# A change to a kernel

A Trainium2 kernel in Tile. Each change is traced through the code before it is run; then its result is given, and at the end why.

## The inputs

From the reference program:

~~~python
D_MODEL = 1024
BATCH = 1
SEQ = 256
DEPTH = 2
HEAD_DIM = 64
MIX_WIDTH = D_MODEL
MOBA_HEADS = 6
MLSTM_HEADS = 4
SWA_Q_HEADS = 6
SWA_KV_HEADS = 2
MOBA_WIDTH = MOBA_HEADS * HEAD_DIM
MLSTM_WIDTH = MLSTM_HEADS * HEAD_DIM
SWA_Q_WIDTH = SWA_Q_HEADS * HEAD_DIM
SWA_KV_WIDTH = SWA_KV_HEADS * HEAD_DIM
MOBA_BLOCK = 256
MOBA_TOPK = 3
MOBA_Q_CHUNK = 64
MLSTM_CHUNK = 64
CONV_WIDTH = 4
SWA_WINDOW = 128
ROPE_THETA = 10000.0
D_FF = 4 * D_MODEL
NORM_EPS = 1e-6
IN_SPLITS = (MOBA_WIDTH, MOBA_WIDTH, MOBA_WIDTH, SWA_Q_WIDTH, SWA_KV_WIDTH, SWA_KV_WIDTH, 2 * MLSTM_WIDTH, MLSTM_WIDTH, MLSTM_WIDTH, MLSTM_HEADS, MLSTM_HEADS)
IN_WIDTH = sum(IN_SPLITS)
kernel_name = 'hybrid_moba_mlstm_swa_block'
_drawn_inputs = setup_inputs
def setup_inputs(seed: int = 0) -> dict:
    key = jax.random.key(seed)
    ks = jax.random.split(key, 17)
    f32 = jnp.float32
    def nrm(k, shape, scale):
        return jax.random.normal(k, shape, f32) * scale
    return {
        'x': nrm(ks[0], (BATCH, SEQ, D_MODEL), 1.0),
        'ln1': 1.0 + nrm(ks[1], (DEPTH, D_MODEL), 0.02),
        'w_in': nrm(ks[2], (DEPTH, D_MODEL, IN_WIDTH), D_MODEL ** -0.5),
        'conv_w': nrm(ks[3], (DEPTH, CONV_WIDTH, 2 * MLSTM_WIDTH), CONV_WIDTH ** -0.5),
        'conv_b': nrm(ks[4], (DEPTH, 2 * MLSTM_WIDTH), 0.02),
        'igate_b': nrm(ks[5], (DEPTH, MLSTM_HEADS), 0.1),
        'fgate_b': jnp.linspace(3.0, 6.0, MLSTM_HEADS, dtype=f32)[None] + nrm(ks[6], (DEPTH, MLSTM_HEADS), 0.1),
        'mlstm_norm': 1.0 + nrm(ks[7], (DEPTH, MLSTM_HEADS, HEAD_DIM), 0.02),
        'moba_q_norm': 1.0 + nrm(ks[8], (DEPTH, HEAD_DIM), 0.02),
        'moba_k_norm': 1.0 + nrm(ks[9], (DEPTH, HEAD_DIM), 0.02),
        'swa_q_norm': 1.0 + nrm(ks[10], (DEPTH, HEAD_DIM), 0.02),
        'swa_k_norm': 1.0 + nrm(ks[11], (DEPTH, HEAD_DIM), 0.02),
        'swa_sinks': nrm(ks[12], (DEPTH, SWA_Q_HEADS), 1.0),
        'w_out': nrm(ks[13], (DEPTH, MIX_WIDTH, D_MODEL), MIX_WIDTH ** -0.5),
        'ln2': 1.0 + nrm(ks[14], (DEPTH, D_MODEL), 0.02),
        'w_up': nrm(ks[15], (DEPTH, D_MODEL, D_FF), D_MODEL ** -0.5),
        'w_down': nrm(ks[16], (DEPTH, D_FF, D_MODEL), D_FF ** -0.5),
    }
def setup_inputs(seed=0):
    import zlib
    import numpy as np
    out = dict(_drawn_inputs(seed))
    spreads = {}
    factors = {'conv_b': 4.236,
     'igate_b': 64.0,
     'mlstm_norm': 4.718,
     'moba_q_norm': 8.0,
     'moba_k_norm': 8.0,
     'swa_q_norm': 8.0,
     'swa_k_norm': 8.0,
     'swa_sinks': 57.353}
    for name, (base, spread) in spreads.items():
        noise = np.random.default_rng([zlib.crc32(name.encode()), seed]).standard_normal(out[name].shape)
        drawn = base * np.exp(spread * noise) if base else spread * noise
        out[name] = __import__('jax').numpy.asarray(drawn.astype(out[name].dtype))
    for name, factor in factors.items():
        out[name] = (out[name] * factor).astype(out[name].dtype)
    return out
~~~

## The kernel

This version passes the check below.

~~~python
import logging
import math
from contextlib import ExitStack
import numpy as np
import concourse.bass as bass
import concourse.tile as tile
from concourse import mybir
from concourse._compat import with_exitstack
F32 = mybir.dt.float32
F32R = mybir.dt.float32r
BF16 = mybir.dt.bfloat16
I32 = mybir.dt.int32
AF = mybir.ActivationFunctionType
OP = mybir.AluOpType
AX = mybir.AxisListType
S = 256
D = 1024
DEPTH = 2
HD = 64
KC = D // 128
W_IN = 2824
FF = 4096
EPS = 1e-6
NEG = -1e30
UNIT = 1040
C_MQ, C_MK, C_MV, C_SQ, C_SK, C_XQK, C_XV = 0, 384, 768, 1152, 1536, 1792, 2304
@with_exitstack
def tile_hybrid_block(ctx: ExitStack, tc: tile.TileContext, x, ln1, w_in, conv_w, conv_b,
                      igate_b, fgate_b, mlstm_norm, moba_q_norm, moba_k_norm, swa_q_norm,
                      swa_k_norm, swa_sinks, w_out, ln2, w_up, w_down, rope, out):
    nc = tc.nc
    V, A, G, T = nc.vector, nc.scalar, nc.gpsimd, nc.tensor
    consts = ctx.enter_context(tc.tile_pool(name="consts", bufs=1))
    wpool = ctx.enter_context(tc.tile_pool(name="wpool", bufs=7))
    work = ctx.enter_context(tc.tile_pool(name="work", bufs=2))
    small = ctx.enter_context(tc.tile_pool(name="small", bufs=4))
    psum = ctx.enter_context(tc.tile_pool(name="psum", bufs=4, space=bass.MemoryType.PSUM))
    A.preload_act_table_set("natural_log_exp_and_others")
    def f32(ap):
        return ap.bitcast(F32)
    def bank(tag):
        return psum.tile([128, 512], F32, name=tag)
    def tmp():
        return work.tile([128, 512], F32, name="tmp", bufs=5)
    def split(hi, lo, src):
        A.activation(hi, src, AF.Copy)
        V.tensor_tensor(lo, src, f32(hi), op=OP.subtract)
    def bcast(src, n):
        return bass.AP(tensor=src.tensor, offset=src.offset, ap=[[0, 128], [1, n]])
    xs = consts.tile([128, 2, D], F32, name="xs")
    xv_ = x[0].rearrange("(b p) c -> p b c", p=128)
    nc.sync.dma_start(xs[:, 0], xv_[:, 0])
    class Unit:
        def __init__(self, src, kc0, nk, cols):
            self.kc0, self.nk, self.cols, self.src = kc0, nk, cols, src
            self.raw = None
        def load(self):
            n = self.nk * self.cols
            r = wpool.tile([128, UNIT], F32, name="raw", bufs=5)
            h = wpool.tile([128, UNIT], F32R, name="whi")
            l = wpool.tile([128, UNIT], F32R, name="wlo")
            shp = dict(k=self.nk)
            nc.sync.dma_start(r[:, :n].rearrange("p (k c) -> p k c", **shp), self.src)
            split(h[:, :n], l[:, :n], r[:, :n])
            self.hi = h[:, :n].rearrange("p (k c) -> p k c", **shp)
            self.lo = l[:, :n].rearrange("p (k c) -> p k c", **shp)
    def w_unit(w, c0, cols, kc0, nk):
        src = w[kc0 * 128:(kc0 + nk) * 128, c0:c0 + cols].rearrange("(k p) c -> p k c", p=128)
        return Unit(src, kc0, nk, cols)
    units = []
    plan = []
    for l in range(DEPTH):
        p = {}
        for key, c0, cols, cuts in (("g", C_XV, 520, 4), ("x", C_XQK, 512, 4),
                                    ("mq", C_MQ, 384, 4), ("mk", C_MK, 384, 4),
                                    ("mv", C_MV, 384, 4), ("sk", C_SK, 256, 2),
                                    ("sq", C_SQ, 384, 4)):
            nk = KC // cuts
            p[key] = [w_unit(w_in[l], c0, cols, i * nk, nk) for i in range(cuts)]
            units += p[key]
        p["o"] = [w_unit(w_out[l], 0, D, i, 1) for i in range(8)]
        units += p["o"]
        for j in range(FF // 512):
            p["up", j] = [w_unit(w_up[l], j * 512, 512, 2 * i, 2) for i in range(4)]
            p["dn", j] = [w_unit(w_down[l][j * 512:(j + 1) * 512], 0, D, i, 1) for i in range(4)]
        units += p["up", 0]
        for j in range(FF // 512):
            if j + 1 < FF // 512:
                units += p["up", j + 1]
            units += p["dn", j]
        plan.append(p)
    AHEAD = 6
    seen = [0]
    def need(us):
        last = max(units.index(u) for u in us)
        while seen[0] < min(len(units), last + 1 + AHEAD):
            units[seen[0]].load()
            seen[0] += 1
    def wk(us, kc):
        for u in us:
            if u.kc0 <= kc < u.kc0 + u.nk:
                return u.hi[:, kc - u.kc0], u.lo[:, kc - u.kc0]
    def load_upto(n):
        while seen[0] < min(len(units), n):
            units[seen[0]].load()
            seen[0] += 1
    g_rows = {}
    def load_g(which, l):
        t = work.tile([128, D], F32, name="grow", bufs=1)
        nc.sync.dma_start(t, bcast((ln1 if which == 1 else ln2)[l], D))
        g_rows[which, l] = t
    load_g(1, 0)
    nc.sync.dma_start(xs[:, 1], xv_[:, 1])
    load_upto(6)
    jp = consts.tile([128, 128], I32, name="jp")
    G.iota(jp, pattern=[[1, 128]], base=0, channel_multiplier=-1)
    ident = consts.tile([128, 128], F32, name="ident")
    V.tensor_scalar(ident, jp, 0.0, None, op0=OP.is_equal)
    identb = consts.tile([128, 128], BF16, name="identb")
    V.tensor_copy(identb, ident)
    eps_t = consts.tile([128, 1], F32, name="eps_t")
    V.memset(eps_t, EPS)
    mask_m = consts.tile([128, 384], BF16, name="mask_m")
    mask_s = consts.tile([128, 384], BF16, name="mask_s")
    mask_t = consts.tile([128, 128], BF16, name="mask_t")
    for m, c, op in ((mask_m, 0, OP.is_gt), (mask_m, 2, OP.is_gt), (mask_s, 0, OP.is_gt),
                     (mask_s, 1, OP.is_le), (mask_s, 2, OP.is_gt), (mask_t, 0, OP.is_lt)):
        V.tensor_scalar(m[:, c * 128:(c + 1) * 128], jp, 0.0, NEG, op0=op, op1=OP.mult)
    V.memset(mask_m[:, 128:256], 0.0)
    ones4 = consts.tile([4, S], F32, name="ones4")
    V.memset(ones4, 1.0)
    sel = consts.tile([36, 4, 128], F32R, name="sel")
    G.memset(f32(sel), 0.0)
    si = tmp().bitcast(I32)[0:36].rearrange("p (h c) -> p h c", h=4)
    G.iota(si, pattern=[[1, 4], [0, 128]], base=0, channel_multiplier=-1)
    V.tensor_scalar(sel[0:4], si[0:4], 0.0, None, op0=OP.is_equal)
    V.tensor_scalar(sel[32:36], si[32:36], -32.0, None, op0=OP.is_equal)
    nmx = consts.tile([36, 384], F32R, name="nmx")
    G.memset(f32(nmx), 0.0)
    rope_t = consts.tile([128, 2, 2, HD], F32, name="rope_t")
    nc.gpsimd.dma_start(rope_t, rope.rearrange("t (b p) c -> p t b c", p=128))
    class Layer:
        pass
    def load_small(l):
        L = Layer()
        q = nc.gpsimd
        gb = small.tile([128, 4, HD], F32, name="gb", bufs=1)
        for i, src in enumerate((moba_q_norm, moba_k_norm, swa_q_norm, swa_k_norm)):
            q.dma_start(gb[:, i], bcast(src[l], HD))
        cwr = small.tile([20, 128], F32, name="cwr", bufs=1)
        q.dma_start(cwr[0:16], conv_w[l].rearrange("t (b c) -> (t b) c", c=128))
        q.dma_start(cwr[16:20], conv_b[l].rearrange("(b c) -> b c", c=128))
        L.bi = small.tile([4, 1], F32, name="bi", bufs=1)
        q.dma_start(L.bi, igate_b[l][:, None])
        L.bf = small.tile([4, 1], F32, name="bf", bufs=1)
        q.dma_start(L.bf, fgate_b[l][:, None])
        L.mn = small.tile([128, 4, HD], F32, name="mn", bufs=1)
        q.dma_start(L.mn.rearrange("p h d -> p (h d)"),
                    bcast(mlstm_norm[l].rearrange("h d -> (h d)"), 256))
        L.sink = small.tile([128, 6], F32, name="sink", bufs=1)
        q.dma_start(L.sink, bcast(swa_sinks[l], 6))
        L.nsink = small.tile([128, 6], F32, name="nsink", bufs=1)
        G.tensor_scalar(L.nsink, L.sink, -1.0, None, op0=OP.mult)
        L.cg = small.tile([128, 4, 2, HD], F32, name="cg", bufs=1)
        L.sg = small.tile([128, 4, 2, HD], F32, name="sg", bufs=1)
        for i in range(4):
            for b in range(2):
                G.tensor_tensor(L.cg[:, i, b], rope_t[:, 0, b], gb[:, i], op=OP.mult)
                G.tensor_tensor(L.sg[:, i, b, 0:32], rope_t[:, 1, b, 0:32], gb[:, i, 32:64],
                                op=OP.mult)
                G.tensor_tensor(L.sg[:, i, b, 32:64], rope_t[:, 1, b, 32:64], gb[:, i, 0:32],
                                op=OP.mult)
        L.cwr = cwr
        return L
    def rsqrt(v, n, scale, post=1.0):
        w = small.tile([128, n], F32, name=f"rs_w{n}")
        V.tensor_scalar(w, v, scale, EPS, op0=OP.mult, op1=OP.add)
        y = small.tile([128, n], F32, name=f"rs_y{n}")
        A.activation(y, w, AF.Ln)
        A.activation(y, y, AF.Exp, scale=-0.5)
        t = small.tile([128, n], F32, name=f"rs_t{n}")
        V.tensor_tensor(t, y, y, op=OP.mult)
        V.tensor_tensor(t, t, w, op=OP.mult)
        V.tensor_scalar(t, t, -0.5 * post, 1.5 * post, op0=OP.mult, op1=OP.add)
        V.tensor_tensor(t, t, y, op=OP.mult)
        return t
    def norm_to_T(tb, which, l, hT, lT):
        g = g_rows[which, l]
        ss = small.tile([128, 2], F32, name="ss")
        for i in range(2):
            c = slice(i * 512, (i + 1) * 512)
            A.activation(tmp(), xs[:, tb, c], AF.Square, accum_out=ss[:, i:i + 1])
        s1 = small.tile([128, 1], F32, name="s1")
        V.tensor_tensor(s1, ss[:, 0:1], ss[:, 1:2], op=OP.add)
        r = rsqrt(s1, 1, 1.0 / D)
        for i in range(2):
            c = slice(i * 512, (i + 1) * 512)
            hn = tmp()
            V.scalar_tensor_tensor(hn, xs[:, tb, c], r, g[:, c], op0=OP.mult, op1=OP.mult)
            ps = bank("sm")
            for k in range(4):
                T.transpose(ps[:, k * 128:(k + 1) * 128], hn[:, k * 128:(k + 1) * 128], ident)
            pv = ps.rearrange("p (k c) -> p k c", k=4)
            ks = slice(i * 4, i * 4 + 4)
            ts = slice(tb * 128, tb * 128 + 128)
            split(hT[:, ks, ts], lT[:, ks, ts], pv)
    def three(ps, pairs, start=True, stop=True):
        n = len(pairs)
        for i, ((sh, sl), (mh, ml)) in enumerate(pairs):
            T.matmul(ps, sh, mh, start=start and i == 0, stop=False)
            T.matmul(ps, sh, ml, start=False, stop=False)
            T.matmul(ps, sl, mh, start=False, stop=stop and i == n - 1)
    def rope_norm(ps, nh, tb, L, gi, post, perm=None):
        n = nh * HD
        pv = ps.rearrange("p (h d) -> p h d", d=HD)
        sq = work.tile([128, 384], F32, name="rn_sq")
        A.activation(sq[:, :n], ps, AF.Square)
        ssq = small.tile([128, 6], F32, name="rn_ss")
        V.tensor_reduce(ssq[:, :nh], sq[:, :n].rearrange("p (h d) -> p h d", d=HD), AX.X, OP.add)
        r = rsqrt(ssq[:, :nh], nh, 1.0 / HD, post)
        qh = work.tile([128, 6, HD], F32, name="rn_q")[:, :nh]
        V.tensor_tensor(qh, pv, r[:, :, None].to_broadcast([128, nh, HD]), op=OP.mult)
        qs = work.tile([128, 6, HD], F32, name="rn_s")[:, :nh]
        for o, i in ((0, 32), (32, 0)):
            V.tensor_tensor(qs[:, :, o:o + 32], qh[:, :, i:i + 32],
                            L.sg[:, gi, tb, None, o:o + 32].to_broadcast([128, nh, 32]), op=OP.mult)
        V.tensor_tensor(qh, qh, L.cg[:, gi, tb, None, :].to_broadcast([128, nh, HD]), op=OP.mult)
        V.tensor_tensor(qh, qh, qs, op=OP.add)
        return qh.rearrange("p h d -> p (h d)")
    def to_T(src, n, dst):
        ps = bank("sm")
        for c in range(n):
            T.transpose(ps[:, c * 128:(c + 1) * 128], src[:, c * 128:(c + 1) * 128], ident)
        return ps
    def attention(qT, kT, vv, heads, mask, ys, sink=None, nsink=None):
        yps = None
        for h, qc, kc, base, kv in heads:
            b = slice(base, base + 64)
            ps = bank("sm")
            T.matmul(ps[:, 0:384], identb, mask, start=True, stop=False)
            T.matmul(ps[:, 0:128], qT[b, qc, 0:128], kT[b, kc, 0:128], start=False, stop=False)
            T.matmul(ps[:, 128:384], qT[b, qc, 128:256], kT[b, kc, 0:256], start=False, stop=True)
            nm = small.tile([128, 2], F32, name="at_nm")
            sm = small.tile([128, 2], F32, name="at_sm")
            p = work.tile([128, 384], F32, name="at_p", bufs=4)
            cuts = (slice(0, 128), slice(128, 384))
            for i, c in enumerate(cuts):
                V.tensor_reduce(nm[:, i:i + 1], ps[:, c], AX.X, OP.max, negate=True)
            if sink is not None:
                V.tensor_tensor(nm, nm, nsink[:, h:h + 1].to_broadcast([128, 2]), op=OP.min)
            for i, c in enumerate(cuts):
                A.activation(p[:, c], ps[:, c], AF.Exp, bias=nm[:, i:i + 1],
                             accum_out=sm[:, i:i + 1])
            if sink is not None:
                es = small.tile([128, 2], F32, name="at_es")
                A.activation(es, nm, AF.Exp, bias=sink[:, h:h + 1])
                V.tensor_tensor(sm, sm, es, op=OP.add)
            V.reciprocal(sm, sm)
            for i, c in enumerate(cuts):
                V.tensor_scalar(p[:, c], p[:, c], sm[:, i:i + 1], None, op0=OP.mult)
            pt = to_T(p, 3, None)
            pT = work.tile([128, 384], F32, name="at_pt", bufs=3)
            A.activation(pT, pt[:, 0:384], AF.Copy)
            if h % 2 == 0:
                yps = bank("sm")
            o = yps[(h % 2) * 64:(h % 2) * 64 + 64]
            d = slice(kv * HD, kv * HD + HD)
            T.matmul(o[:, 0:128], vv[0][:, d], pT[:, 0:128], start=True, stop=True)
            T.matmul(o[:, 128:256], vv[0][:, d], pT[:, 128:256], start=True, stop=False)
            T.matmul(o[:, 128:256], vv[1][:, d], pT[:, 256:384], start=False, stop=True)
            if h % 2 == 1:
                hi, lo = ys(h // 2)
                split(hi, lo, yps[:, 0:256])
    lay = load_small(0)
    for l in range(DEPTH):
        p = plan[l]
        L = lay
        hT = work.tile([128, KC, S], F32R, name="hT", bufs=1)
        lT = work.tile([128, KC, S], F32R, name="lT", bufs=1)
        def tok(kc, tb):
            ts = slice(tb * 128, tb * 128 + 128)
            return hT[:, kc, ts], lT[:, kc, ts]
        def proj(us, tb, c0, n, ps, view=None):
            pairs = []
            for kc in range(KC):
                h, lo = wk(us, kc)
                h, lo = h[:, c0:c0 + n], lo[:, c0:c0 + n]
                if view:
                    h, lo = view(h), view(lo)
                pairs.append((tok(kc, tb), (h, lo)))
            three(ps, pairs)
        yh = [None] * 4
        yl = [None] * 4
        def ytile(c):
            if yh[c // 2] is None:
                yh[c // 2] = work.tile([128, 2, S], F32R, name="fh", bufs=5)
                yl[c // 2] = work.tile([128, 2, S], F32R, name="fl", bufs=5)
            return yh[c // 2][:, c % 2], yl[c // 2][:, c % 2]
        norm_to_T(0, 1, l, hT, lT)
        need(p["g"])
        pg = {}
        for tb in range(2):
            if tb == 1:
                norm_to_T(1, 1, l, hT, lT)
            for i, (c0, n) in enumerate(((256, 264), (0, 256))):
                pg[tb, i] = bank("acc")
                proj(p["g"], tb, c0, n, pg[tb, i][:, :n])
        load_g(2, l)
        cw = small.tile([128, 20], F32, name="cw", bufs=1)
        cps = bank("sm")
        T.transpose(cps[:, 0:20], L.cwr, ident[0:20, 0:20])
        V.tensor_copy(cw, cps[:, 0:20])
        sig, vaug = [], []
        gps = bank("sm")
        for tb in range(2):
            gt = small.tile([128, 8], F32, name="gt")
            V.tensor_copy(gt, pg[tb, 0][:, 256:264])
            for i in range(2):
                c = i * 256 + tb * 128
                T.transpose(gps[0:4, c:c + 128], gt[:, i * 4:i * 4 + 4], ident)
            sg = work.tile([128, 256], F32, name="sig")
            A.activation(sg, pg[tb, 0][:, 0:256], AF.Exp, scale=-1.0)
            V.tensor_scalar(sg, sg, 1.0, None, op0=OP.add)
            V.reciprocal(sg, sg)
            sig.append(sg)
            va = work.tile([128, 4, 65], F32, name="vaug")
            G.memset(va[:, :, 64:65], 1.0)
            A.activation(va[:, :, 0:64], pg[tb, 1][:, 0:256].rearrange("p (h d) -> p h d", d=HD),
                         AF.Copy)
            vaug.append(va)
        def row(name):
            return work.tile([4, S], F32, name=name, bufs=1)
        fx, na, Bc, Gs, Ms = (row(n) for n in ("fx", "na", "Bc", "Gs", "Ms"))
        V.tensor_scalar(fx, gps[0:4, 256:512], L.bf, None, op0=OP.add)
        V.scalar_tensor_tensor(na, fx, -1.0, fx, op0=OP.mult, op1=OP.min)
        A.activation(na, na, AF.Exp)
        A.activation(na, na, AF.Ln, bias=1.0)
        V.scalar_tensor_tensor(fx, fx, 0.0, na, op0=OP.min, op1=OP.subtract)
        V.tensor_tensor_scan(Bc, ones4, fx, 0.0, OP.mult, OP.add)
        V.scalar_tensor_tensor(Gs, gps[0:4, 0:256], L.bi, Bc, op0=OP.add, op1=OP.subtract)
        V.tensor_tensor_scan(Ms, Gs, Gs, 0.0, OP.max, OP.max)
        V.tensor_scalar(nmx[0:4, 0:256], Ms, -1.0, None, op0=OP.mult)
        V.scalar_tensor_tensor(nmx[32:36, 0:256], Ms, -1.0, f32(nmx[0:4, 0:256]),
                               op0=OP.mult, op1=OP.subtract)
        V.tensor_copy(nmx[:, 256:384], f32(nmx[:, 128:256]))
        V.scalar_tensor_tensor(Bc, Bc, -1.0, Ms, op0=OP.mult, op1=OP.subtract)
        gcp = bank("sm")
        for tb in range(2):
            ts = slice(tb * 128, tb * 128 + 128)
            T.transpose(gcp[:, tb * 4:tb * 4 + 4], Gs[:, ts], ident[0:4, 0:4])
            T.transpose(gcp[:, 8 + tb * 4:12 + tb * 4], Bc[:, ts], ident[0:4, 0:4])
        gcol = small.tile([128, 2, 4], F32, name="gcol", bufs=1)
        ecol = small.tile([128, 2, 4], F32, name="ecol", bufs=1)
        V.tensor_copy(gcol.rearrange("p a b -> p (a b)"), gcp[:, 0:8])
        A.activation(ecol.rearrange("p a b -> p (a b)"), gcp[:, 8:16], AF.Exp)
        need(p["x"])
        lqk = work.tile([128, 4, S], F32, name="lqk", bufs=1)
        for half in range(2):
            ps = bank("acc")
            for i in range(2):
                cb = half * 2 + i
                pairs = []
                for kc in range(KC):
                    h, lo = wk(p["x"], kc)
                    cs = slice(cb * 128, cb * 128 + 128)
                    pairs.append(((h[:, cs], lo[:, cs]), (hT[:, kc], lT[:, kc])))
                three(ps[:, i * 256:(i + 1) * 256], pairs)
            z = tmp().rearrange("p (a b) -> p a b", a=2)
            for i in range(2):
                cb = half * 2 + i
                pc = ps[:, i * 256:(i + 1) * 256]
                V.tensor_scalar(z[:, i], pc, cw[:, 12 + cb:13 + cb], cw[:, 16 + cb:17 + cb],
                                op0=OP.mult, op1=OP.add)
                for j in range(1, 4):
                    V.scalar_tensor_tensor(z[:, i, j:], pc[:, :S - j],
                                           cw[:, (3 - j) * 4 + cb:(3 - j) * 4 + cb + 1], z[:, i, j:],
                                           op0=OP.mult, op1=OP.add)
            e = tmp().rearrange("p (a b) -> p a b", a=2)
            A.activation(e, z, AF.Exp, scale=-1.0)
            V.tensor_scalar(e, e, 1.0, None, op0=OP.add)
            V.reciprocal(e, e)
            V.tensor_tensor(lqk[:, half * 2:half * 2 + 2], z, e, op=OP.mult)
        nps = [bank("sm") for _ in range(2)]
        for h in range(4):
            b = slice((h % 2) * 64, (h % 2) * 64 + 64)
            qT, kT = lqk[b, h // 2], lqk[b, 2 + h // 2]
            wps = bank("sm")
            T.matmul(wps[:, 0:384], sel[:, h], nmx, start=True, stop=False)
            T.matmul(wps[:, 0:128], identb, mask_t, start=False, stop=False)
            T.matmul(wps[:, 256:384], identb, mask_t, start=False, stop=True)
            w = work.tile([128, 384], F32, name="at_p", bufs=4)
            A.activation(w[:, 0:256], wps[:, 0:256], AF.Exp, bias=gcol[:, 0, h:h + 1])
            A.activation(w[:, 256:384], wps[:, 256:384], AF.Exp, bias=gcol[:, 1, h:h + 1])
            sps = bank("sm")
            T.matmul(sps[:, 0:256], kT[:, 0:128], qT[:, 0:256], start=True, stop=True)
            T.matmul(sps[:, 256:384], kT[:, 128:256], qT[:, 128:256], start=True, stop=True)
            V.scalar_tensor_tensor(w, sps[:, 0:384], HD ** -0.5, w, op0=OP.mult, op1=OP.mult)
            d = slice(h * 65, h * 65 + 65)
            T.matmul(nps[0][:, d], w[:, 0:128], vaug[0][:, h], start=True, stop=True)
            T.matmul(nps[1][:, d], w[:, 128:256], vaug[0][:, h], start=True, stop=False)
            T.matmul(nps[1][:, d], w[:, 256:384], vaug[1][:, h], start=False, stop=True)
        for tb in range(2):
            nv = nps[tb][:, 0:260].rearrange("p (h d) -> p h d", d=65)
            dn = small.tile([128, 4, 1], F32, name="ml_d")
            V.tensor_copy(dn, nv[:, :, 64:65])
            V.scalar_tensor_tensor(dn, dn, -1.0, dn, op0=OP.mult, op1=OP.max)
            V.tensor_tensor(dn, dn, ecol[:, tb, :, None], op=OP.max)
            V.reciprocal(dn, dn)
            hh = work.tile([128, 4, HD], F32, name="ml_h")
            V.tensor_tensor(hh, nv[:, :, 0:64], dn.to_broadcast([128, 4, HD]), op=OP.mult)
            V.tensor_tensor(hh, hh, sig[tb].rearrange("p (h d) -> p h d", d=HD), op=OP.mult)
            sq = work.tile([128, 384], F32, name="rn_sq")
            sqv = sq[:, :256].rearrange("p (h d) -> p h d", d=HD)
            A.activation(sqv, hh, AF.Square)
            ssq = small.tile([128, 6], F32, name="rn_ss")
            V.tensor_reduce(ssq[:, 0:4], sqv, AX.X, OP.add)
            r = rsqrt(ssq[:, 0:4], 4, 1.0 / HD)
            V.tensor_tensor(hh, hh, r[:, :, None].to_broadcast([128, 4, HD]), op=OP.mult)
            V.tensor_tensor(hh, hh, L.mn, op=OP.mult)
            ps = to_T(hh.rearrange("p h d -> p (h d)"), 2, None)
            for c in range(2):
                hi, lo = ytile(3 + c)
                ts = slice(tb * 128, tb * 128 + 128)
                split(hi[:, ts], lo[:, ts], ps[:, c * 128:(c + 1) * 128])
        def qk_part(key, gi, post, name):
            need(p[key])
            dst = work.tile([128, 3, S], F32, name=name, bufs=1)
            for tb in range(2):
                ps = bank("acc")
                view = None
                o = ps[:, 0:384]
                if key == "sq":
                    view = lambda a: a.rearrange("p (k g d) -> p g k d", k=2, g=3)
                    o = o.rearrange("p (g k d) -> p g k d", k=2, g=3)
                proj(p[key], tb, 0, 384, o, view)
                r = rope_norm(ps[:, 0:384], 6, tb, L, gi, post)
                t = to_T(r, 3, None)
                A.activation(dst[:, :, tb * 128:(tb + 1) * 128],
                             t[:, 0:384].rearrange("p (c t) -> p c t", c=3), AF.Copy)
            return dst
        mqT = qk_part("mq", 0, HD ** -0.5, "mqT")
        mkT = qk_part("mk", 1, 1.0, "mkT")
        need(p["mv"])
        mv = []
        for tb in range(2):
            ps = bank("acc")
            proj(p["mv"], tb, 0, 384, ps[:, 0:384])
            v = work.tile([128, 384], F32, name="mv")
            A.activation(v, ps[:, 0:384], AF.Copy)
            mv.append(v)
        attention(mqT, mkT, mv, [(h, h // 2, h // 2, (h % 2) * 64, h) for h in range(6)],
                  mask_m, lambda i: ytile(i))
        need(p["sk"])
        skT = work.tile([128, 1, S], F32, name="skT", bufs=1)
        sv = []
        sqT = qk_part("sq", 2, HD ** -0.5, "sqT")
        for tb in range(2):
            ps = bank("acc")
            proj(p["sk"], tb, 0, 256, ps[:, 0:256])
            v = work.tile([128, 128], F32, name="sv")
            A.activation(v, ps[:, 128:256], AF.Copy)
            sv.append(v)
            r = rope_norm(ps[:, 0:128], 2, tb, L, 3, 1.0)
            t = to_T(r, 1, None)
            A.activation(skT[:, 0, tb * 128:(tb + 1) * 128], t[:, 0:128], AF.Copy)
        attention(sqT, skT, sv, [(h, h % 3, 0, (h // 3) * 64, h // 3) for h in range(6)],
                  mask_s, lambda i: ytile(5 + i), L.sink, L.nsink)
        h2 = work.tile([128, KC, S], F32R, name="hT", bufs=1)
        l2 = work.tile([128, KC, S], F32R, name="lT", bufs=1)
        need(p["o"])
        order = [3, 4, 0, 1, 2, 5, 6, 7]
        for tb in range(2):
            po = [bank("acc") for _ in range(2)]
            ts = slice(tb * 128, tb * 128 + 128)
            for n in range(2):
                cs = slice(n * 512, n * 512 + 512)
                pairs = []
                for kc in order:
                    h, lo = wk(p["o"], kc)
                    yhi, ylo = ytile(kc)
                    pairs.append(((yhi[:, ts], ylo[:, ts]), (h[:, cs], lo[:, cs])))
                three(po[n], pairs)
                V.tensor_tensor(xs[:, tb, cs], xs[:, tb, cs], po[n], op=OP.add)
            norm_to_T(tb, 2, l, h2, l2)
        if l + 1 < DEPTH:
            load_g(1, l + 1)
            lay = load_small(l + 1)
        rT = {}
        def square(ps, hi, lo):
            r = tmp()
            A.activation(r, ps, AF.Relu)
            V.tensor_tensor(r, r, r, op=OP.mult)
            split(hi, lo, r)
        def up(j):
            need(p["up", j])
            for q in range(2):
                hi = work.tile([128, 2, S], F32R, name="fh", bufs=5)
                lo = work.tile([128, 2, S], F32R, name="fl", bufs=5)
                rT[j, q] = hi, lo
                ps = bank("sm")
                for i in range(2):
                    cs = slice((q * 2 + i) * 128, (q * 2 + i) * 128 + 128)
                    pairs = []
                    for kc in range(KC):
                        wh, wl = wk(p["up", j], kc)
                        pairs.append(((wh[:, cs], wl[:, cs]), (h2[:, kc], l2[:, kc])))
                    three(ps[:, i * 256:(i + 1) * 256], pairs)
                square(ps, hi.rearrange("p a b -> p (a b)"), lo.rearrange("p a b -> p (a b)"))
        pd = {}
        def down(j, tb):
            need(p["dn", j])
            ts = slice(tb * 128, tb * 128 + 128)
            for n in range(2):
                cs = slice(n * 512, n * 512 + 512)
                if (tb, n) not in pd:
                    pd[tb, n] = bank("acc")
                pairs = []
                for f in range(4):
                    wh, wl = wk(p["dn", j], f)
                    hi, lo = rT[j, f // 2]
                    pairs.append(((hi[:, f % 2, ts], lo[:, f % 2, ts]), (wh[:, cs], wl[:, cs])))
                three(pd[tb, n], pairs, start=j == 0, stop=j == NJ - 1)
        def finish(tb):
            for n in range(2):
                cs = slice(n * 512, n * 512 + 512)
                V.tensor_tensor(xs[:, tb, cs], xs[:, tb, cs], pd[tb, n], op=OP.add)
                if l == DEPTH - 1:
                    nc.sync.dma_start(out[0, tb * 128:(tb + 1) * 128, cs], xs[:, tb, cs])
        NJ = FF // 512
        up(0)
        for j in range(NJ):
            if j + 1 < NJ:
                up(j + 1)
            for tb in range(2):
                down(j, tb)
                if j == NJ - 1:
                    finish(tb)
_INS = ["x", "ln1", "w_in", "conv_w", "conv_b", "igate_b", "fgate_b", "mlstm_norm", "moba_q_norm",
        "moba_k_norm", "swa_q_norm", "swa_k_norm", "swa_sinks", "w_out", "ln2", "w_up", "w_down"]
def _rope():
    f = np.float32
    inv = f(10000.0) ** (-np.arange(0, HD, 2, dtype=f) / f(HD))
    ang = np.arange(S, dtype=f)[:, None] * inv[None, :].astype(f)
    c, s = np.cos(ang).astype(f), np.sin(ang).astype(f)
    return np.stack([np.concatenate([c, c], 1), np.concatenate([-s, s], 1)])
def kernel(**inputs):
    import concourse.bacc as _bacc
    from concourse.bass_utils import run_bass_kernel_spmd as _run
    nc = _bacc.Bacc("TRN2", target_bir_lowering=False, num_devices=1)
    arrays, args = {}, []
    given = {n: np.ascontiguousarray(inputs[n]) for n in _INS}
    given["rope"] = _rope()
    for name, a in given.items():
        arrays[f"in_{name}_dram"] = a
        args.append(nc.dram_tensor(f"in_{name}_dram", a.shape, mybir.dt.from_np(a.dtype),
                                   kind="ExternalInput").ap())
    args.append(nc.dram_tensor("out_0_dram", (1, S, D), F32, kind="ExternalOutput").ap())
    with tile.TileContext(nc, schedule_with_timeline_sim=True) as tc:
        tile_hybrid_block(tc, *args)
    r = _run(nc, [arrays], core_ids=[0])
    return r.results[0]["out_0_dram"]
~~~

## The check

Each version is built for the chip and then run in the instruction-level simulator with its race detector on. The run must end, and the outputs must be finite and agree with the reference within bounds. A version can fail by a data race, a semaphore race, a deadlock, NaN or inf, wrong values, a read of memory that it has not written, or a refusal by the build. The simulator fills memory that was never written with NaN and refuses most reads of bytes that still belong to an earlier tile. Tile gives a tile its slot at its first write; tiles of one tag take their slots in the order in which the code first writes them, while other ready work may be reordered; a deadlock over slots is found when the kernel is built. The race detector takes semaphore waits and drains, with what follows from them, as order. Queue order serves between TensorE's matmuls and transposes, except in the row-tile case below; on another engine it does not order a compute instruction's write after an earlier compute instruction's read, whatever the distance. It also counts as data races, when nothing orders them, two engines on one PSUM bank and 32-partition quadrant, reads included; two matmuls from different row tiles of one tiling mode into one bank and quadrant; and two Pool instructions in which different Q7 cores both read or both write the same 16 partitions, the cores being counted from each operand's start partition. A wait on an engine's compute instruction covers its earlier compute instructions. Most reads of SBUF or PSUM bytes last written under another tensor's name are refused, padding included.

## Change 1, to the kernel above

~~~diff
--- before.py
+++ after.py
@@ -34,12 +34,12 @@
     wpool = ctx.enter_context(tc.tile_pool(name="wpool", bufs=7))
     work = ctx.enter_context(tc.tile_pool(name="work", bufs=2))
     small = ctx.enter_context(tc.tile_pool(name="small", bufs=4))
-    psum = ctx.enter_context(tc.tile_pool(name="psum", bufs=4, space=bass.MemoryType.PSUM))
+    psum = ctx.enter_context(tc.tile_pool(name="psum", bufs=8, space=bass.MemoryType.PSUM))
     A.preload_act_table_set("natural_log_exp_and_others")
     def f32(ap):
         return ap.bitcast(F32)
     def bank(tag):
-        return psum.tile([128, 512], F32, name=tag)
+        return psum.tile([128, 512], F32, name="ps")
     def tmp():
         return work.tile([128, 512], F32, name="tmp", bufs=5)
     def split(hi, lo, src):
@@ -90,15 +90,14 @@
             units += p["dn", j]
         plan.append(p)
     AHEAD = 6
+    DEEP = 2
     seen = [0]
-    def need(us):
-        last = max(units.index(u) for u in us)
-        while seen[0] < min(len(units), last + 1 + AHEAD):
-            units[seen[0]].load()
-            seen[0] += 1
+    def need(u):
+        load_upto(units.index(u) + 1 + AHEAD)
     def wk(us, kc):
         for u in us:
             if u.kc0 <= kc < u.kc0 + u.nk:
+                need(u)
                 return u.hi[:, kc - u.kc0], u.lo[:, kc - u.kc0]
     def load_upto(n):
         while seen[0] < min(len(units), n):
@@ -184,6 +183,10 @@
         V.tensor_scalar(t, t, -0.5 * post, 1.5 * post, op0=OP.mult, op1=OP.add)
         V.tensor_tensor(t, t, y, op=OP.mult)
         return t
+    def sigmoid(o, v):
+        A.activation(o, v, AF.Exp, scale=-1.0)
+        A.activation(o, o, AF.Ln, bias=1.0)
+        A.activation(o, o, AF.Exp, scale=-1.0)
     def norm_to_T(tb, which, l, hT, lT):
         g = g_rows[which, l]
         ss = small.tile([128, 2], F32, name="ss")
@@ -233,8 +236,9 @@
             T.transpose(ps[:, c * 128:(c + 1) * 128], src[:, c * 128:(c + 1) * 128], ident)
         return ps
     def attention(qT, kT, vv, heads, mask, ys, sink=None, nsink=None):
-        yps = None
-        for h, qc, kc, base, kv in heads:
+        cuts = (slice(0, 128), slice(128, 384))
+        y = {}
+        def scores(h, qc, kc, base, kv):
             b = slice(base, base + 64)
             ps = bank("sm")
             T.matmul(ps[:, 0:384], identb, mask, start=True, stop=False)
@@ -243,7 +247,6 @@
             nm = small.tile([128, 2], F32, name="at_nm")
             sm = small.tile([128, 2], F32, name="at_sm")
             p = work.tile([128, 384], F32, name="at_p", bufs=4)
-            cuts = (slice(0, 128), slice(128, 384))
             for i, c in enumerate(cuts):
                 V.tensor_reduce(nm[:, i:i + 1], ps[:, c], AX.X, OP.max, negate=True)
             if sink is not None:
@@ -258,19 +261,27 @@
             V.reciprocal(sm, sm)
             for i, c in enumerate(cuts):
                 V.tensor_scalar(p[:, c], p[:, c], sm[:, i:i + 1], None, op0=OP.mult)
+            return p
+        def values(p, h, qc, kc, base, kv):
             pt = to_T(p, 3, None)
             pT = work.tile([128, 384], F32, name="at_pt", bufs=3)
             A.activation(pT, pt[:, 0:384], AF.Copy)
             if h % 2 == 0:
-                yps = bank("sm")
-            o = yps[(h % 2) * 64:(h % 2) * 64 + 64]
+                y[h // 2] = bank("sm")
+            o = y[h // 2][(h % 2) * 64:(h % 2) * 64 + 64]
             d = slice(kv * HD, kv * HD + HD)
             T.matmul(o[:, 0:128], vv[0][:, d], pT[:, 0:128], start=True, stop=True)
             T.matmul(o[:, 128:256], vv[0][:, d], pT[:, 128:256], start=True, stop=False)
             T.matmul(o[:, 128:256], vv[1][:, d], pT[:, 256:384], start=False, stop=True)
             if h % 2 == 1:
                 hi, lo = ys(h // 2)
-                split(hi, lo, yps[:, 0:256])
+                split(hi, lo, y[h // 2][:, 0:256])
+        ps = {}
+        for n in range(len(heads) + DEEP):
+            if n < len(heads):
+                ps[n] = scores(*heads[n])
+            if n >= DEEP:
+                values(ps.pop(n - DEEP), *heads[n - DEEP])
     lay = load_small(0)
     for l in range(DEPTH):
         p = plan[l]
@@ -297,7 +308,6 @@
                 yl[c // 2] = work.tile([128, 2, S], F32R, name="fl", bufs=5)
             return yh[c // 2][:, c % 2], yl[c // 2][:, c % 2]
         norm_to_T(0, 1, l, hT, lT)
-        need(p["g"])
         pg = {}
         for tb in range(2):
             if tb == 1:
@@ -319,9 +329,8 @@
                 c = i * 256 + tb * 128
                 T.transpose(gps[0:4, c:c + 128], gt[:, i * 4:i * 4 + 4], ident)
             sg = work.tile([128, 256], F32, name="sig")
-            A.activation(sg, pg[tb, 0][:, 0:256], AF.Exp, scale=-1.0)
-            V.tensor_scalar(sg, sg, 1.0, None, op0=OP.add)
-            V.reciprocal(sg, sg)
+            V.tensor_scalar(sg, pg[tb, 0][:, 0:256], -80.0, None, op0=OP.max)
+            sigmoid(sg, sg)
             sig.append(sg)
             va = work.tile([128, 4, 65], F32, name="vaug")
             G.memset(va[:, :, 64:65], 1.0)
@@ -353,7 +362,6 @@
         ecol = small.tile([128, 2, 4], F32, name="ecol", bufs=1)
         V.tensor_copy(gcol.rearrange("p a b -> p (a b)"), gcp[:, 0:8])
         A.activation(ecol.rearrange("p a b -> p (a b)"), gcp[:, 8:16], AF.Exp)
-        need(p["x"])
         lqk = work.tile([128, 4, S], F32, name="lqk", bufs=1)
         for half in range(2):
             ps = bank("acc")
@@ -376,9 +384,8 @@
                                            cw[:, (3 - j) * 4 + cb:(3 - j) * 4 + cb + 1], z[:, i, j:],
                                            op0=OP.mult, op1=OP.add)
             e = tmp().rearrange("p (a b) -> p a b", a=2)
-            A.activation(e, z, AF.Exp, scale=-1.0)
-            V.tensor_scalar(e, e, 1.0, None, op0=OP.add)
-            V.reciprocal(e, e)
+            V.tensor_scalar(e, z, -80.0, None, op0=OP.max)
+            sigmoid(e, e)
             V.tensor_tensor(lqk[:, half * 2:half * 2 + 2], z, e, op=OP.mult)
         nps = [bank("sm") for _ in range(2)]
         for h in range(4):
@@ -423,7 +430,6 @@
                 ts = slice(tb * 128, tb * 128 + 128)
                 split(hi[:, ts], lo[:, ts], ps[:, c * 128:(c + 1) * 128])
         def qk_part(key, gi, post, name):
-            need(p[key])
             dst = work.tile([128, 3, S], F32, name=name, bufs=1)
             for tb in range(2):
                 ps = bank("acc")
@@ -440,7 +446,6 @@
             return dst
         mqT = qk_part("mq", 0, HD ** -0.5, "mqT")
         mkT = qk_part("mk", 1, 1.0, "mkT")
-        need(p["mv"])
         mv = []
         for tb in range(2):
             ps = bank("acc")
@@ -450,7 +455,6 @@
             mv.append(v)
         attention(mqT, mkT, mv, [(h, h // 2, h // 2, (h % 2) * 64, h) for h in range(6)],
                   mask_m, lambda i: ytile(i))
-        need(p["sk"])
         skT = work.tile([128, 1, S], F32, name="skT", bufs=1)
         sv = []
         sqT = qk_part("sq", 2, HD ** -0.5, "sqT")
@@ -467,7 +471,6 @@
                   mask_s, lambda i: ytile(5 + i), L.sink, L.nsink)
         h2 = work.tile([128, KC, S], F32R, name="hT", bufs=1)
         l2 = work.tile([128, KC, S], F32R, name="lT", bufs=1)
-        need(p["o"])
         order = [3, 4, 0, 1, 2, 5, 6, 7]
         for tb in range(2):
             po = [bank("acc") for _ in range(2)]
@@ -492,7 +495,6 @@
             V.tensor_tensor(r, r, r, op=OP.mult)
             split(hi, lo, r)
         def up(j):
-            need(p["up", j])
             for q in range(2):
                 hi = work.tile([128, 2, S], F32R, name="fh", bufs=5)
                 lo = work.tile([128, 2, S], F32R, name="fl", bufs=5)
@@ -508,7 +510,6 @@
                 square(ps, hi.rearrange("p a b -> p (a b)"), lo.rearrange("p a b -> p (a b)"))
         pd = {}
         def down(j, tb):
-            need(p["dn", j])
             ts = slice(tb * 128, tb * 128 + 128)
             for n in range(2):
                 cs = slice(n * 512, n * 512 + 512)
~~~

### Trace

1. The hunks, in order.
 - `psum` goes from `bufs=4` to `bufs=8`, and `bank(tag)` names every tile "ps". The tags "acc" and "sm" (4 banks each) become one tag of 8 banks.
 - `DEEP = 2` is added. `need` takes one unit and calls `load_upto`, and `wk` calls `need(u)`. Tags raw (5), whi (7), wlo (7).
 - `sigmoid(o, v)`: three ScalarE activations in place.
 - `attention` is split into `scores` and `values` with a lag of 2. Tags at_nm, at_sm, at_es, at_p (4), at_pt (3), and a dict `y` of banks.
 - All the `need(p[...])` calls go: g, x, q/k, mv, sk, o, up, dn.
 - The `sig` and `e` computations become a clamp at -80 followed by `sigmoid`.

2. PSUM space. One tile is `[128, 512]` F32, which is 2048 bytes per partition, one bank. Eight of them are 16 KiB, exactly the 8 banks that the Trainium skill's PSUM page gives. It fits.

3. Does `need` load each unit before it is read? `load_upto(units.index(u) + 1 + AHEAD)` loads through index i+6, and `wk` reads `u.hi` after the call. First trip: i = 0, and `load_upto(6)` has already loaded 0..5; now unit 6 loads. Middle: `sq` is used before `sk`. If sk0 is index k, sq3 is k+5 and loads run to k+11. Unit sk0 was already loaded, because lower indices come first. Last: `min(len(units), n)` stops the loop. `load_upto` is defined after `need` in the same function, but nothing calls `need` before the layer loop. Closed.

4. `sigmoid`. With v >= -80, exp(80) is about 5.5e34, below the fp32 maximum; Exp(-80) is about 1.8e-35, finite. For v = 0: exp gives 1, ln 2, exp(-ln 2) = 0.5. The value is right. `V.tensor_scalar(sg, pg[tb, 0][:, 0:256], -80.0, ...)` has one PSUM input on VectorE and an SBUF output, which is legal. `e` is written from `z` before `sigmoid(e, e)` reads it. Exp and Ln are both in the preloaded set. Likely closed.

5. `attention`, 6 heads, n = 0..7. n=0: scores 0. n=1: scores 1. n=2: scores 2, then values 0. n=5: scores 5, values 3. n=6 and n=7: values 4 and 5. Live `at_p` tiles: n-2, n-1 and n, so 3 of 4 slots. `y[0]` is first written by values 0 and read by the split in values 1; the next is `y[1]` at values 2. Banks open at once: one score bank per recent head, one transpose bank and one y bank, well under 8. Each tile's first write can go ahead without a later tile's. Closed.

6. The merged tag in the g phase. First writes in code order: norm banks (2), pg (0,0), (0,1), norm banks (2), pg (1,0), (1,1), cps, gps. The four pg banks, cps and gps make 6 live at most, since the norm banks drain through `split`. In the MLP: up(0) 2, up(1) 2, the four pd, then up(2). The pd banks hold 4 and the up banks rotate through the other 4. In the mLSTM, nps holds 2 and wps/sps rotate. No deadlock here.

7. The o phase holds both scarce resources. There are eight units, `[w_unit(w_out[l], 0, D, i, 1) for i in range(8)]`, while whi and wlo have 7 slots. The loop is `for tb in range(2)`, then `for n in range(2)`, then all of `order = [3, 4, 0, 1, 2, 5, 6, 7]`. So every o unit is read in tb = 0 and again in tb = 1, and none of o0..o6 is released before its tb = 1, n = 1 read.
 Slots: once sq and sk are done, o0..o6 take the 7 slots. o7 needs one of them back.
 Question: can o7 ever get its slot? The tb = 0 chains run o3, o4, o0, o1, o2, o5, o6 and stop at o7. The only way on is for the tb = 1 chains to run ahead over o0..o6 and release a slot. Each needs its po bank and the o and y tiles, not xs, so by data they are ready.

8. How the version before got through: the banks there were `po = [bank("acc") ...]` and tb = 0 and tb = 1 together need 4 acc banks, exactly `bufs=4`. `norm_to_T(tb, 2, l, h2, l2)` between them used "sm", a different tag, so it put no order on the acc first writes. The tb = 1 matmuls could go ahead of the stalled tb = 0 ends, and o0..o6 came free.

9. Now with the single tag "ps". First writes in code order are: po(tb 0, n 0), po(tb 0, n 1), the two banks of `norm_to_T(0, 2, ...)`, then po(tb 1, n 0), po(tb 1, n 1). Tiles of one tag are first written in that order, however many of the 8 banks are free.
 - The norm bank's first write is `T.transpose(ps[...], hn[...], ident)`.
 - `hn` reads `xs[:, tb, c]` scaled by `r`, from squares of the whole row, so it needs both `V.tensor_tensor(xs[:, tb, cs], xs[:, tb, cs], po[n], op=OP.add)` of tb = 0.
 - Those adds need both tb = 0 chains to end, which needs o7.
 - o7 needs a slot of whi and wlo held by o0..o6.
 - That slot needs the tb = 1, n = 1 matmul reading that unit.
 - Those matmuls write po(tb 1, n 1), whose first write must come after the norm bank's.
 The circle closes.

10. Is there a way out? Slots left by earlier units do not help: whi has 7 in all and o0..o6 come before o7 in first-write order, so they hold all 7. Fetching order does not help either: `wk` for kc = 3 asks for index o3 + 6, which records the o7 load before the first o matmul, yet recording it gives it no slot. The raw tag does not matter, since `split` still has to write whi. More PSUM banks do not matter, since the order, not the count, holds tb = 1 back. Both layers meet it, layer 0 first.

11. Weighing. Loading, attention and the other bank counts close, and sigmoid likely does. The o phase waits in a circle on every schedule, by the slot rule and the first-write order. It is a cycle over slots, found at the build, before any simulation. The forecast is a deadlock.

Verdict before the run: it deadlocks (chance of passing: 6 in 100).

### Result

The version deadlocked.

~~~text
DeadlockException: Deadlock detected!
Tile grow_1836 (needed by I-1837, InstDMACopy from kernel.py::109) is waiting for a slot of tag 'grow' (without tag= or offset=, a tile's tag is its name) of pool 'work' (bufs=1); all of that tag's slots are held by grow_382.
Tile whi_1623 (needed by I-1626, InstActivation from kernel.py::46) is waiting for a slot of tag 'whi' (without tag= or offset=, a tile's tag is its name) of pool 'wpool' (bufs=7); all of that tag's slots are held by whi_1201, whi_1207, whi_1213, whi_1219, whi_1225, whi_1231, whi_1617.
Tile raw_1652 (needed by I-1655, InstDMACopy from kernel.py::63) is waiting for a slot of tag 'raw' (without tag= or offset=, a tile's tag is its name) of pool 'wpool' (bufs=5); all of that tag's slots are held by raw_1622, raw_1628, raw_1634, raw_1640, raw_1646.
If the tiles on a line above must be live at the same time, raise bufs= for their tag or give some of them another tag.
  line 559, in kernel: with tile.TileContext(nc, schedule_with_timeline_sim=True) as tc:
~~~

## Trying a fix

Steps 7, 9 and 10 found it: `whi_1623` is o7; `whi_1201` to `whi_1231` are o0..o5 and `whi_1617` is o6, all 7 slots. Each awaits a tb = 1 read, ordered behind the tb = 0 norm banks. The repair must place those banks after all four `po` banks.

~~~diff
--- before.py
+++ after.py
@@ -485,4 +485,5 @@
                 three(po[n], pairs)
                 V.tensor_tensor(xs[:, tb, cs], xs[:, tb, cs], po[n], op=OP.add)
+        for tb in range(2):
             norm_to_T(tb, 2, l, h2, l2)
         if l + 1 < DEPTH:
~~~

All four `po` banks are now first written before any norm bank, and no `po` chain needs `h2` or the updated `xs`. The tb = 1 chains can read o0..o6, free a slot and admit o7. Four of eight banks stay open; space is unchanged. The g, q, k and MLP phases reread at most four units, plus two waiting sk units, within seven. A hidden fault in the MLP or the value bounds is the remaining risk. Chance of passing: 88 in 100.

The patched version passed the check.

The run confirms that writing the four `po` banks first ends the deadlock, and that no second fault was hidden for the check; the patched version was not run on a chip. The patch cures the fault for the check and keeps the change's single tag "ps" and its eight banks. It gives up no order that seven weight slots could have used, since the `tb` 0 chains cannot end before both `tb` 1 `po` banks have been written. Placing the norm banks after all four `po` banks is not the only repair, as the try put it: with a separate tag for the norm banks, as before the change, the `po` banks would not wait for them either. Feeding both halves unit by unit is another place to mend.

## Why change 1 failed

The rule that decides the case is the check's: tiles of one tag are first written in the order in which the code writes them, however many banks are free. The message does not name "ps", so that link rests on the rule and the code. Before the change, `po` had the tag "acc" with four banks and `norm_to_T` used "sm", so the `tb` 1 chains could run ahead and free a weight slot.

On a chip. The build stops while the instructions are being ordered, so no program exists and nothing reaches a chip.

The trace in hindsight. Steps 7 to 10 decided it, and they hold: seven slots for eight units, with the shared tag barring `tb` 1 from running ahead. The loads of o0 to o5 are recorded in the `sq` projection, and those of o6 and o7 at the first `o` lookup. The five `raw` holders are o7's and the four of `p["up", 0]`, with the next unit waiting. The trace named no second fault, and the patched version showed none. It passed with seven `whi` and `wlo` slots and one bank tag, so the order of the first writes was enough to mend.

To carry over. When two pool tags are merged, list the first writes in code order and check whether any tile now waits behind one whose inputs need slots that come free only after the later tile's first write.
